# Two-layer mixer trunk with attention, convolution, recurrence, feed-forward and expert layers

A Trainium2 kernel in Tile, and a series of changes to it. Each change is traced through the code, then its result is given.

The kernel streams weight tiles through `raws`, splits each into a high and a low part on ACT and DVE, and multiplies them on PE with three matmul terms. `Flow` sets the written order: each step prepares weights two steps ahead, runs the oldest matmuls, and then runs some closures from a first-in, first-out queue, such as `scores`, `turn` or `k_scale`. Each `mixer` call joins a gated convolution, causal attention and a recurrent scan; a feed-forward layer follows the first and a routed expert layer the second. Semaphores and slots come from the framework, which tracks accesses in the order the code traces them. Inside `tc.manual_schedule(engines={PE})` the PE instructions keep that written order, while other engines may be reordered.

## The inputs

The reference program's inputs, by name, type and shape:

~~~text
x: float32 [1, 256, 1024]
norm_mix: float32 [2, 1024]
w_in: float32 [2, 1024, 7168]
conv_a_w: float32 [2, 3, 512]
wo_a: float32 [2, 512, 1024]
q_norm: float32 [2, 64]
k_norm: float32 [2, 64]
wo_b: float32 [2, 512, 1024]
conv_c_w: float32 [2, 4, 512]
conv_c_b: float32 [2, 512]
rg_w_r: float32 [2, 8, 64, 64]
rg_b_r: float32 [2, 512]
rg_w_i: float32 [2, 8, 64, 64]
rg_b_i: float32 [2, 512]
rg_lambda: float32 [2, 512]
wo_c: float32 [2, 512, 1024]
w_o: float32 [2, 1024, 1024]
norm_ffn: float32 [2, 1024]
ffn_w_gate: float32 [1, 1024, 2816]
ffn_w_up: float32 [1, 1024, 2816]
ffn_w_down: float32 [1, 2816, 1024]
moe_router: float32 [1, 1024, 8]
moe_w_gate: float32 [1, 8, 1024, 3584]
moe_w_up: float32 [1, 8, 1024, 3584]
moe_w_down: float32 [1, 8, 3584, 1024]
~~~

## The kernel

This version passes the check below. Parts that the changes do not touch are left out, as marked.

~~~python
from collections import deque
import numpy as np
import concourse.bass as bass
import concourse.tile as tile
from concourse import mybir
from concourse._compat import with_exitstack
F32 = mybir.dt.float32
FR = mybir.dt.float32r
I32 = mybir.dt.int32
AF = mybir.ActivationFunctionType
OP = mybir.AluOpType
AX = mybir.AxisListType
PSUM = bass.MemoryType.PSUM
P = 128
D = 1024
KT = 8
S = 256
L = 2
NH = 8
NE = 8
F1 = 2816
FT1 = F1 // P
F2 = 3584
NC2 = F2 // 512
EPS = 1e-6
CAP = 128
RAWS = 6
AHEAD = 2
RATE = 1.25
MRATE = 0.34
TURN = 5
K_ID, K_SUT, K_IOTA, K_MASK = 0, 128, 256, 384
K_COS = 640
K_SIN = 896
K_HSEL = 1152
K_TRI = 1154
K_N = 1218
Q_NM = 0
Q_NF = 16
Q_CA = 32
Q_CC = 56
Q_CB = 88
Q_BR = 96
Q_BI = 104
Q_LAM = 112
Q_QK = 120
Q_RT = 128
Q_N = 192
SWAP = list(range(8, 16)) + list(range(8)) + list(range(16, 32))
XA, BA, CA, QQ, KK, VV, XC, GC, GATE = range(9)
def _b(ap, pos, shape):
    return ap.unsqueeze(pos).to_broadcast(shape)
@with_exitstack
def trunk(ctx, tc, xt, cst, par, rgw, w_in, w_br, w_o, f_gu, f_d, m_g, m_u, m_d, out):
    nc = tc.nc
    dve, act, pe = nc.vector, nc.scalar, nc.tensor
    const = ctx.enter_context(tc.tile_pool(name="const", bufs=1))
    state = ctx.enter_context(tc.tile_pool(name="state", bufs=1))
    raws = ctx.enter_context(tc.tile_pool(name="raws", bufs=6))
    parts = ctx.enter_context(tc.tile_pool(name="parts", bufs=3))
    acts = ctx.enter_context(tc.tile_pool(name="acts", bufs=2))
    xs = [state.tile([P, 4, S], F32, tag=f"x{i}", name=f"x{i}") for i in range(2)]
    def xk(k):
        return xs[k // 4][:, k % 4]
    def x2(k):
        return xs[k // 4][:, k % 4:k % 4 + 2]
    par_t = const.tile([P, Q_N], F32, name="par_t")
    cst_t = const.tile([P, K_N], F32, name="cst_t")
    ones = const.tile([P, P], F32, name="ones")
    nc.gpsimd.memset(ones, 1.0)
    act.dma_start(par_t, par)
    for j in range(4):
        nc.sync.dma_start(x2(2 * j), xt[:, 2 * j:2 * j + 2])
    ident = cst_t[:, K_ID:K_ID + P]
    sut = cst_t[:, K_SUT:K_SUT + P]
    iota = cst_t[:, K_IOTA:K_IOTA + P]
    mask = cst_t[:, K_MASK:K_MASK + 256]
    cosT = cst_t[:, K_COS:K_COS + 256]
    sinT = cst_t[:, K_SIN:K_SIN + 256]
    hsel = cst_t[:, K_HSEL:K_HSEL + 2]
    tri = cst_t[:, K_TRI:K_TRI + 64].rearrange("p (a b) -> p a b", a=8)
    router = par_t[:, Q_RT:Q_RT + 64].rearrange("p (k e) -> p k e", k=KT)
    eps_t = const.tile([P, 1], F32, name="eps_t")
    dve.memset(eps_t, EPS)
    act.activation(const.tile([P, 1], F32, name="warm"), eps_t, AF.Square)
    sp2 = const.tile([P, 8], F32, name="sp2")
    sp4 = const.tile([P, 8], F32, name="sp4")
    hb = const.tile([P, 16], F32, name="hb")
    def softplus_consts():
        lam = par_t[:, Q_LAM:Q_LAM + 8]
        dve.tensor_scalar(hb, par_t[:, Q_BR:Q_BR + 16], 0.5, None, OP.mult)
        t = [const.tile([P, 8], F32, name=f"spt{i}") for i in range(5)]
# ... lines 93 to 110 left out
    U, H = 1024, 2048
    def load(raw, src, o, n, pieces=1):
        n = min(n - o, H)
        step = n // pieces
        for i in range(0, n, step):
            nc.sync.dma_start(raw[:, i:i + step], src[:, o + i:o + i + step])
        return raw
    def unit():
        return raws.tile([P, H], F32, tag="raw", name="raw")
    def tiles(src, n, new=unit, pieces=1):
        st = {}
        def get(i):
            o = i * U
            if o % H == 0:
                st["raw"] = load(new(), src, o, n, pieces)
            return split(st["raw"], o % H, min(U, n - o))
        return get
    def split(raw, o, n):
        hi = parts.tile([P, U], FR, tag="whi", name="whi")
        lo = parts.tile([P, U], FR, tag="wlo", name="wlo")
        r = raw[:, o:o + n]
        act.copy(hi[:, :n], r)
        dve.tensor_tensor(lo[:, :n], r, hi[:, :n].bitcast(F32), OP.subtract)
        return hi, lo
    def mm3(ps, wh, wl, at, xh, xl, first, last):
        n = len(xh)
        for k in range(n):
            w = wh[:, (at + k) * P:(at + k + 1) * P]
            pe.matmul(ps, w, xh[k], start=first and k == 0, stop=False)
            pe.matmul(ps, w, xl[k], start=False, stop=False)
        for k in range(n):
            pe.matmul(ps, wl[:, (at + k) * P:(at + k + 1) * P], xh[k], start=False, stop=last and k == n - 1)
    def split_act(hi, lo, src, scale=None):
        if scale is None:
            act.copy(hi, src)
            dve.tensor_tensor(lo, src, hi.bitcast(F32), OP.subtract)
        else:
            act.activation(hi, src, AF.Copy, scale=scale)
            dve.scalar_tensor_tensor(lo, src, scale, hi.bitcast(F32), OP.mult, OP.subtract)
    def two(shape, name):
        t = acts.tile([P, 2] + shape[1:], FR, tag="hx", name=name)
        return t[:, 0], t[:, 1]
    psums = []
    def bank(tag, bufs, name):
        return psums[-1].tile([P, 512], F32, tag=tag, bufs=bufs, name=name)
    def bank2(tag, bufs, name):
        return bank(tag, bufs, name).rearrange("p (a b) -> p a b", a=2)
    class Flow:
        def __init__(self):
            self.ahead = deque()
            self.queue = deque()
            self.lag = []
            self.rate, self.due = 1.0, 0.0
        def push(self, *fs):
            self.queue.extend(fs)
        def soon(self, *fs):
            self.lag.extend(fs)
        def settle(self):
            while self.lag:
                lag, self.lag = self.lag, []
                for f in lag:
                    f()
        def flush(self, n=None):
            while self.queue and (n is None or n > 0):
                self.queue.popleft()()
                n = None if n is None else n - 1
        def until(self, mark):
            while mark not in done:
                self.queue.popleft()()
        def step(self, prep, mm):
            self.ahead.append((prep(), mm))
            if len(self.ahead) > AHEAD:
                self.run()
        def run(self):
            w, mm = self.ahead.popleft()
            lag, self.lag = self.lag, []
            mm(w)
            for f in lag:
                f()
            self.due = min(self.due + self.rate, 3.0)
            self.flush(int(self.due))
            self.due -= int(self.due)
        def end(self):
            while self.ahead:
                self.run()
# ... lines 196 to 217 left out
    class Norm:
        def __init__(self, col):
            self.g = par_t[:, col:col + KT]
            self.xh, self.xl = two([P, KT, S], "xg")
            self.ps = bank("sm", 3, "ps_st")
        def pair(self, j):
            self.split(j)
            self.square(j)
            if j == 3:
                flow.soon(self.sums, self.finish)
        def split(self, j):
            for k in (2 * j, 2 * j + 1):
                split_act(self.xh[:, k], self.xl[:, k], xk(k), self.g[:, k:k + 1])
        def square(self, j):
            sq = acts.tile([P, 2, S], F32, tag="sq", bufs=2, name="sq")
            act.activation(sq, x2(2 * j), AF.Square)
            if j == 0:
                self.sq = sq
            else:
                dve.tensor_tensor(self.sq, self.sq, sq, OP.add)
        def sums(self):
            for b in range(2):
                pe.matmul(self.ps[:, :S], ones, self.sq[:, b], start=b == 0, stop=b == 1)
        def finish(self):
            rstd = acts.tile([P, S], F32, tag="rstd", name="rstd")
            act.activation(rstd, self.ps[:, :S], AF.Sqrt, bias=eps_t, scale=1.0 / D)
            dve.reciprocal(rstd, rstd)
            self.rstd, self._rb = rstd, _b(rstd, 1, [P, 2, S])
        @property
        def rb(self):
            return self._rb
        def raw_parts(self):
            return self.xh, self.xl
        def parts(self):
            return self.hh, self.hl
        def normed(self):
            def one(j):
                def f():
                    if j == 0:
                        self.hh, self.hl = two([P, KT, S], "xn")
                    t = acts.tile([P, 2, S], F32, tag="sq", bufs=2, name="xr")
                    dve.tensor_tensor(t, x2(2 * j), self.rb, OP.mult)
                    for b in range(2):
                        k = 2 * j + b
                        split_act(self.hh[:, k], self.hl[:, k], t[:, b], self.g[:, k:k + 1])
                return f
            return [one(j) for j in range(4)]
    class Norms:
        def __init__(self, col):
            self.col = col
        def pair(self, j):
            if j == 0:
                self.norm = Norm(self.col)
            self.norm.pair(j)
    def mixer(l, norm, mp):
        def t2(name, bufs=2, dt=F32):
            return mp.tile([P, 2, S], dt, tag=name, bufs=bufs, name=name)
        rg_t = mp.tile([P, 2, 4, P], F32, tag="rg", name="rg")
        flow.push(lambda: nc.sync.dma_start(rg_t, rgw[l]))
        late, lateA = [], []
        xc = {}
        xcv = [t2("xcv") for _ in range(2)]
        gl = [t2("gl") for _ in range(2)]
        ccw = par_t[:, Q_CC + 16 * l:Q_CC + 16 * l + 16].rearrange("p (k b) -> p k b", k=4)
        ccb = par_t[:, Q_CB + 4 * l:Q_CB + 4 * l + 4]
        def ev_xc(j, ps):
            if j == 0:
                xc["p"] = mp.tile([P, 4, S + 3], F32, tag="xcp", name="xcp")
                nc.gpsimd.memset(xc["p"][:, :, 0:3], 0.0)
            xcp = xc["p"]
            act.copy(xcp[:, 2 * j:2 * j + 2, 3:S + 3], ps)
            def conv():
                for b in range(2):
                    f = 2 * j + b
                    o = xcv[j][:, b]
                    act.activation(o, xcp[:, f, 3:S + 3], AF.Identity, bias=ccb[:, f:f + 1], scale=ccw[:, 3, f:f + 1])
                    for k in range(3):
                        dve.scalar_tensor_tensor(o, xcp[:, f, k:k + S], ccw[:, k, f:f + 1], o, OP.mult, OP.add)
            late.append(conv)
        def ev_gc(j, ps):
            g = gl[j]
            act.copy(g, ps)
            def gelu():
                w = t2("gt", 3)
                act.activation(w, g, AF.Square, scale=0.044715 ** 0.5)
                dve.scalar_tensor_tensor(w, w, 1.0, g, OP.add, OP.mult)
                act.activation(w, w, AF.Tanh, scale=0.7978845608028654)
                dve.scalar_tensor_tensor(g, w, 1.0, g, OP.add, OP.mult)
            late.append(gelu)
        co = {}
        def recur(j):
            st = {}
            def gates():
                z = [bank2("sm", 3, "ps_z") for _ in range(2)]
                tr, ti = t2("l1", 1), t2("l2", 1)
                for i, t in ((0, tr), (1, ti)):
                    for b in range(2):
                        pe.matmul(z[i][:, b], rg_t[:, i, 2 * j + b], xcv[j][:, b], start=True, stop=True)
                    for b in range(2):
                        c = 8 * i + 4 * l + 2 * j + b
                        act.activation(t[:, b], z[i][:, b], AF.Tanh, bias=hb[:, c:c + 1], scale=0.5)
                st.update(tr=tr, ti=ti)
            def decay():
                tr, ti = st["tr"], st["ti"]
                a, w = t2("l3", 1), t2("l4", 1)
                for b in range(2):
                    f = 4 * l + 2 * j + b
                    act.activation(a[:, b], tr[:, b], AF.Exp, bias=sp4[:, f:f + 1], scale=sp4[:, f:f + 1])
                    act.activation(tr[:, b], tr[:, b], AF.Tanh, bias=sp2[:, f:f + 1], scale=sp2[:, f:f + 1])
                dve.scalar_tensor_tensor(w, a, 1.0, tr, OP.add, OP.mult)
                dve.tensor_scalar(w, w, 0.0, None, OP.min)
                dve.tensor_scalar(a, w, 1.0, None, OP.add)
                dve.scalar_tensor_tensor(w, a, 1.0, w, OP.add, OP.mult)
                dve.scalar_tensor_tensor(ti, ti, 1.0, xcv[j], OP.add, OP.mult)
                act.activation(w, w, AF.Sqrt, scale=-1.0)
                st.update(a=a, w=w)
            def scan():
                a, w, ti, tr = st["a"], st["w"], st["ti"], st["tr"]
                dve.tensor_tensor(ti, ti, w, OP.mult)
                for b in range(2):
                    dve.tensor_tensor_scan(tr[:, b], a[:, b], ti[:, b], 0.0, op0=OP.mult, op1=OP.add)
                dve.scalar_tensor_tensor(ti, gl[j], 0.25, tr, OP.mult, OP.mult)
                if j == 0:
                    co["h"] = mp.tile([P, 4, S], FR, tag="brh", bufs=2, name="ch")
                    co["l"] = mp.tile([P, 4, S], FR, tag="brl", bufs=2, name="cl")
                split_act(co["h"][:, 2 * j:2 * j + 2], co["l"][:, 2 * j:2 * j + 2], ti)
                if j == 1:
                    done.add(f"c{l}")
            return [gates, decay, scan]
        cv = {}
        qk = [[None] * 2 for _ in range(2)]
        ps_st = bank("at", 2, "ps_q")
        ps_s = ps_st[:, 0:32].rearrange("p (i t h) -> p i t h", i=2, t=2)
        def ev_qk(i):
            gain = par_t[:, Q_QK + 4 * l + 2 * i:Q_QK + 4 * l + 2 * i + 2]
            def ev(j, ps):
                sh = t2("gt", 3)
                sq = t2("gt", 3)
                r = mp.tile([P, 2, S], F32, tag=f"qk{i}{j}", name=f"qk{i}{j}")
                act.activation(sq, ps, AF.Square)
                dve.stream_shuffle(sh, ps, SWAP)
                dve.scalar_tensor_tensor(r, ps, gain[:, 0:1], _b(cosT, 1, [P, 2, S]), OP.mult, OP.mult)
                def sums():
                    for b in range(2):
                        for tt in range(2):
                            f = 2 * j + b
                            pe.matmul(ps_s[:, i, tt, 2 * f:2 * f + 2], sq[:, b, tt * P:tt * P + P], hsel, start=True, stop=True)
# ... lines 365 to 369 left out
        rqk = mp.tile([P, 2, 2, 8], F32, tag="rqk", name="rqk")
        rq = rqk[:, 0]
        def qk_stats():
            act.activation(rqk, ps_s, AF.Sqrt, bias=eps_t)
            dve.reciprocal(rqk, rqk)
            kx = mp.tile([P, 2, 8, 64], F32, tag="xcp", name="kx")
            for t in range(2):
                act.copy(kx[:, t], _b(rqk[:, 1, t], 2, [P, 8, 64]))
            cv["kx"] = kx
        def k_scale(j):
            def f():
                pk = bank2("sm", 3, "ps_k")
                for b in range(2):
                    f_ = 2 * j + b
                    for t in range(2):
                        w = cv["kx"][:, t, 2 * f_:2 * f_ + 2].rearrange("p h d -> p (h d)")
                        pe.matmul(pk[:, b, t * P:t * P + P], w, ident, start=True, stop=True)
                dve.tensor_tensor(qk[1][j], qk[1][j], pk, OP.mult)
            return f
        v = mp.tile([P, 2, 512], F32, tag="v", name="v")
        def values():
            st = {}
            get = tiles(w_in[l, VV], 4096)
            def mm(i):
                def f(w):
# ... lines 395 to 404 left out
                                          stop=k == KT - 1 and w is lo)
                    if i == 3:
                        ps, rt = bank("sm", 3, "ps_t"), mp.tile([P, 2], F32, tag="rt", name="rt")
                        for t in range(2):
                            pe.matmul(ps[:, t:t + 1], norm.rstd[:, t * P:t * P + P], ident[:, 0:1], start=True, stop=True)
                        dve.tensor_copy(rt, ps[:, 0:2])
                        for t in range(2):
                            act.activation(v[:, t], st["ps"][t], AF.Copy, scale=rt[:, t:t + 1])
                return f
            for i in range(4):
                flow.step(lambda i=i: get(i), mm(i))
        def ev_xa(j, ps):
            if j == 0:
                cv["xa"] = [t2("xa") for _ in range(2)]
                cv["ua"] = mp.tile([P, 4, S + 2], F32, tag="ua", name="ua")
                nc.gpsimd.memset(cv["ua"][:, :, 0:2], 0.0)
                cv["ah"] = mp.tile([P, 4, S], FR, tag="brh", bufs=2, name="ah")
                cv["al"] = mp.tile([P, 4, S], FR, tag="brl", bufs=2, name="al")
            dve.tensor_tensor(cv["xa"][j], ps, norm.rb, OP.mult)
        caw = par_t[:, Q_CA + 12 * l:Q_CA + 12 * l + 12].rearrange("p (k b) -> p k b", k=3)
        def ev_ca(j, ps):
            ua, xa = cv["ua"], cv["xa"]
            dve.tensor_tensor(ua[:, 2 * j:2 * j + 2, 2:S + 2], xa[j], ps, OP.mult)
            def conv():
                for b in range(2):
                    f = 2 * j + b
                    o = xa[j][:, b]
                    act.activation(o, ua[:, f, 2:S + 2], AF.Copy, scale=caw[:, 2, f:f + 1])
                    for k in range(2):
                        dve.scalar_tensor_tensor(o, ua[:, f, k:k + S], caw[:, k, f:f + 1], o, OP.mult, OP.add)
            def out():
                dve.tensor_tensor(xa[j], xa[j], cv["ba", j], OP.mult)
                split_act(cv["ah"][:, 2 * j:2 * j + 2], cv["al"][:, 2 * j:2 * j + 2], xa[j])
                if j == 1:
                    done.add(f"a{l}")
            lateA.extend([conv, out])
        def ev_ba(j, ps):
            cv["ba", j] = t2(f"l{j + 1}", 1)
            dve.tensor_tensor(cv["ba", j], ps, norm.rb, OP.mult)
        bo = {}
        def pair(f):
            hv = [slice(64 * i, 64 * i + 64) for i in range(2)]
            spans = ((0, slice(0, 128)), (1, slice(128, 384)))
            st = {}
            def scores():
                pss = [bank("at", 2, "ps_s") for _ in range(2)]
                q, k = qk[0][f // 2][:, f % 2], qk[1][f // 2][:, f % 2]
                for i, ps in enumerate(pss):
                    pe.matmul(ps[:, 0:128], q[hv[i], 0:128], k[hv[i], 0:128], start=True, stop=True)
                for i, ps in enumerate(pss):
                    pe.matmul(ps[:, 128:384], q[hv[i], 128:256], k[hv[i]], start=True, stop=True)
                st["sm"] = []
                for i, ps in enumerate(pss):
                    h = 2 * f + i
                    sm = mp.tile([P, 384], F32, tag="sm", bufs=4, name="sm")
                    mx = mp.tile([P, 6], F32, tag="mx", bufs=4, name="mx")
                    for t, sl in spans:
                        dve.tensor_tensor_reduce(sm[:, sl], ps[:, sl], mask[:, 128:256] if t == 0 else mask, rq[:, t, h:h + 1], -3e38,
                                                 OP.add, OP.max, mx[:, t:t + 1])
                    dve.tensor_scalar(mx[:, 0:2], mx[:, 0:2], -0.125, None, OP.mult)
                    for t, sl in spans:
                        act.activation(sm[:, sl], sm[:, sl], AF.Exp, bias=mx[:, t:t + 1], scale=0.125,
                                       accum_out=mx[:, 2 + t:3 + t])
                    dve.reciprocal(mx[:, 4:6], mx[:, 2:4])
                    for t, sl in spans:
                        act.activation(sm[:, sl], sm[:, sl], AF.Copy, scale=mx[:, 4 + t:5 + t])
                    st["sm"].append(sm)
            def turn():
                st["pT"] = []
                for sm in st["sm"]:
                    pt = bank("sm", 3, "ps_pt")
                    for i in range(3):
                        pe.transpose(pt[:, i * P:i * P + P], sm[:, i * P:i * P + P], ident)
                    pT = mp.tile([P, 384], F32, tag="pT", bufs=2, name="pT")
                    act.copy(pT, pt[:, 0:384])
                    st["pT"].append(pT)
            def values():
                po = bank("sm", 3, "ps_o")
                hs = [slice((2 * f + i) * 64, (2 * f + i) * 64 + 64) for i in range(2)]
                for i, pT in enumerate(st["pT"]):
                    pe.matmul(po[hv[i], 0:256], v[:, 0, hs[i]], pT[:, 0:256], start=True, stop=False)
                for i, pT in enumerate(st["pT"]):
                    pe.matmul(po[hv[i], 128:256], v[:, 1, hs[i]], pT[:, 256:384], start=False, stop=True)
                if f == 0:
                    bo["h"] = mp.tile([P, 4, S], FR, tag="brh", bufs=2, name="bh")
                    bo["l"] = mp.tile([P, 4, S], FR, tag="brl", bufs=2, name="bl")
                split_act(bo["h"][:, f], bo["l"][:, f], po[:, 0:256])
                if f == 3:
                    done.add(f"b{l}")
            return scores, turn, values
        mg = mp.tile([P, KT, S], F32, tag="mg", name="mg")
        mo = {}
        def branch(i, n, ys, mark=None):
            sig = {}
            for hf in range(2):
                def ev_g(j, ps):
                    t = t2("gt", 3)
                    act.activation(t, ps, AF.Tanh, scale=0.5)
                    sig[j] = t
                def ev_y(j, ps, hf=hf):
                    q = 4 * hf + 2 * j
                    m = mg[:, q:q + 2]
                    if n == 0:
                        dve.scalar_tensor_tensor(m, sig[j], 1.0, ps, OP.add, OP.mult)
                    else:
                        dve.scalar_tensor_tensor(sig[j], sig[j], 1.0, ps, OP.add, OP.mult)
                        dve.tensor_tensor(m, m, sig[j], OP.add)
                    if n == 2:
                        if q == 0:
# ... lines 514 to 531 left out
        flow.push(hs[0][0], hs[1][0])
        flow.rate = RATE
        blocks(w_in[l, XC], KT, norm.parts, ev_xc)
        flow.push(*lateA)
# ... lines 536 to 549 left out
    def mix_out(l, ms, after, end=True):
        for hf in range(2):
            def ev_o(j, ps, hf=hf):
                q = 4 * hf + 2 * j
                dve.tensor_tensor(x2(q), x2(q), ps, OP.add)
                after(q // 2)
            def ev_1(b, ps, hf=hf):
                k = 4 * hf + b
                dve.tensor_tensor(xk(k), xk(k), ps, OP.add)
                if b % 2 == 1:
                    after(k // 2)
            blocks(w_o[l, hf], KT, ms, ev_o if end else ev_1, single=not end)
        if end:
            flow.end()
    def ffn(norm, after, fp):
        th = fp.tile([P, FT1, S], FR, name="th")
        tl = fp.tile([P, FT1, S], FR, name="tl")
        flow.push(*norm.normed())
        hold = {}
        def ev(c, late):
            def f(j, ps):
                if j == 0:
                    s = fp.tile([P, 2, S], F32, tag="s", bufs=2, name="s")
                    if not late:
                        dve.tensor_tensor(s, ps, norm.rb, OP.mult)
                        act.activation(s, s, AF.Silu)
                    else:
                        act.activation(s, ps, AF.Silu)
                    hold["s"] = s
                else:
                    s = hold["s"]
                    if not late:
                        dve.tensor_tensor(s, s, norm.rb, OP.mult)
                    dve.tensor_tensor(s, s, ps, OP.mult)
                    split_act(th[:, 2 * c:2 * c + 2], tl[:, 2 * c:2 * c + 2], s)
            return f
        for c in range(F1 // 256):
            late = c > 1
            blocks(f_gu[c], KT, norm.parts if late else norm.raw_parts, ev(c, late))
        for m in range(KT):
            st = {}
            get = tiles(f_d[m], FT1 * P)
            def mm(i, m=m, st=st):
                def f(w):
                    hi, lo = w
                    if i == 0:
                        st["ps"] = bank("mm", 3, "ps_d")
                    o, n = 8 * i, min(8, FT1 - 8 * i)
                    mm3(st["ps"][:, :S], hi, lo, 0, [th[:, o + k] for k in range(n)], [tl[:, o + k] for k in range(n)],
                        i == 0, i == 2)
                    if i == 2:
                        dve.tensor_tensor(xk(m), xk(m), st["ps"][:, :S], OP.add)
                        if m % 2 == 1:
                            after(m // 2)
                return f
            for i in range(3):
                flow.step(lambda i=i, get=get: get(i), mm(i))
        flow.end()
    class Moe:
        def __init__(self, ep):
            self.ep = ep
            self.n_raw = 0
            self.x = self.more = None
            self.g = par_t[:, Q_NF + 8:Q_NF + 16]
        def tile(self, shape, name, dt=F32, bufs=1, tag=None):
            return self.ep.tile(shape, dt, tag=tag or name, bufs=bufs, name=name)
        def pair(self, j):
            if j == 0:
                self.acc = self.tile([P, 2, D], "acc")
                self.h2h, self.h2l = two([P, 2, D], "h2")
                self.ps_l = [bank("sm", 3, "ps_l") for _ in range(2)]
                self.ps_v = [bank(t, b, "ps_v") for t, b in (("sm", 3), ("at", 2))]
                self.exact = acts.tile([P, 2, P], FR, tag="rstd", name="exact")
                act.copy(self.exact[:, 0], sut)
                act.copy(self.exact[:, 1], ones)
                self.gr = self.tile([P, KT, 8], "gr")
                dve.tensor_tensor(self.gr, router, _b(self.g, 2, [P, KT, 8]), OP.mult)
            sq = acts.tile([P, 2, S], F32, tag="sq", bufs=2, name="sq")
            if j == 2:
                self.warm = self.tile([P, 1], "warm")
                act.activation(self.warm, eps_t, AF.Sqrt)
            act.activation(sq, x2(2 * j), AF.Square)
            def sums():
                for t in range(2):
                    for k in (2 * j, 2 * j + 1):
                        pe.matmul(self.ps_l[t][:, 0:8], xk(k)[:, t * P:t * P + P], self.gr[:, k], start=k == 0, stop=k == KT - 1)
                if j == 3:
                    self.logits()
            def squares():
                for t in range(2):
                    for k in (2 * j, 2 * j + 1):
                        pe.matmul(self.ps_v[t][:, 0:1], sq[:, k % 2, t * P:t * P + P], ones[:, 0:1], start=k == 0, stop=k == KT - 1)
            def turn():
                ps = bank2(*(("mm", 3) if j < 3 else ("sm", 3)), "ps_tr")
                for t in range(2):
                    for b in range(2):
# ... lines 646 to 649 left out
                def low():
                    dve.tensor_tensor(self.h2l[:, :, c], self.acc[:, :, c], self.h2h[:, :, c].bitcast(F32), OP.subtract)
# ... lines 652 to 656 left out
        def logits(self):
            self.lg = self.tile([P, 2, 8], "lg")
            for t in range(2):
                dve.tensor_copy(self.lg[:, t], self.ps_l[t][:, 0:8])
        def route(self):
            T = self.tile
# ... lines 663 to 666 left out
            sq, sel = acts.tile([P, 2, S], F32, tag="sq", bufs=2, name="gt"), T([P, 2, 8], "sel", FR)
            gt, eq = (sq[:, i, 0:128].rearrange("p (t a b) -> p t a b", t=2, a=8) for i in range(2))
            la, lb = _b(lg, 2, [P, 2, 8, 8]), _b(lg, 3, [P, 2, 8, 8])
            dve.tensor_tensor(gt, la, lb, OP.is_gt)
            dve.tensor_tensor(eq, la, lb, OP.is_equal)
            dve.tensor_tensor(eq, eq, _b(tri, 1, [P, 2, 8, 8]), OP.mult)
            dve.tensor_tensor(gt, gt, eq, OP.add)
            cnt = T([P, 2, 8], "cnt")
            dve.tensor_reduce(cnt, gt, AX.X, OP.add)
            dve.tensor_scalar(sel, cnt, 1.5, None, OP.is_lt)
            ps_r = bank("sm", 3, "ps_r")
            pe.matmul(ps_r[:, 0:16], self.exact[:, 0], sel.rearrange("p t e -> p (t e)"), start=True, stop=False)
            pe.matmul(ps_r[:, 8:16], self.exact[:, 1], sel[:, 0], start=False, stop=True)
# ... lines 680 to 684 left out
        def weigh(self):
            T = self.tile
            lg, sel, rt = self.lg, self.sel, self.rt
            dve.reciprocal(rt, rt)
            ps_n, cmax = bank("sm", 2, "ps_n"), T([P, 1], "cmax")
            pe.matmul(ps_n[:, 0:8], ones, sel[:, 0], start=True, stop=False)
            pe.matmul(ps_n[:, 0:8], ones, sel[:, 1], start=False, stop=True)
# ... lines 692 to 709 left out
        def places(self, p, rk):
            oh = self.tile([P, 2, 2, P], "oh", FR)
            shape = [P, 2, 2, P]
            dve.tensor_tensor(oh, iota.unsqueeze(1).unsqueeze(1).to_broadcast(shape), _b(rk[:, :, 2 * p:2 * p + 2], 3, shape), OP.is_equal)
            return oh
        def gather(self, p, oh, tag, bufs):
            if self.x is None:
                self.x = self.tile([P, 2, 3, KT, P], "x_e", FR)
# ... lines 718 to 720 left out
                def one(f=f):
                    if f:
                        evac(f - 1)
                    if f < KT:
                        hold[f] = bank2(tag, bufs, "ps_x")[:, 0]
                        for i, src in enumerate((self.h2h, self.h2l)):
                            for t in range(2):
                                pe.matmul(hold[f], src[:, t, f * P:f * P + P], oh[:, t].rearrange("p e s -> p (e s)"),
                                          start=i + t == 0, stop=i + t == 2)
                fs.append(one)
            def evac(f):
                ps = hold[f].rearrange("p (e s) -> p e s", e=2)
                split_act(x[:, 0, :, f], x[:, 1, :, f], ps, self.g[:, f:f + 1])
            return x, fs
        def slots(self, p, oh):
            ps = bank("sm", 2, "ps_rs")
            for e in range(2):
                for t in range(2):
                    pe.matmul(ps[:, 2 * e:2 * e + 2], oh[:, t, e].bitcast(F32), self.rc[:, t, 2 * p + e], start=t == 0, stop=t == 1)
            rs = self.tile([P, 2, 2], "rs", bufs=2)
            dve.tensor_copy(rs, ps[:, 0:4].rearrange("p (e i) -> p e i", e=2))
            return rs
        def back(self, e, oh):
            ps = bank("sm", 2, "ps_c")
            for t in range(2):
                pe.transpose(ps[:, t * P:t * P + P], oh[:, t, e % 2].bitcast(F32), ident)
            ct = acts.tile([P, S], FR, tag="rstd", name="ct")
            act.copy(ct, ps[:, 0:S])
            return ct
        def unit(self):
            r = self.n_raw % (8 + RAWS)
            self.n_raw += 1
            if 2 <= r < 2 + RAWS:
                return self.ep.tile([P, H], F32, tag="raw", bufs=RAWS, name="raw")
            if r < 6 + RAWS:
                return unit()
            if self.more is None:
                self.more = acts.tile([P, 2, H], F32, tag="hx", name="more")
            return self.more[:, r - 6 - RAWS]
        def experts(self, rk, first):
            st = {}
            rk = rk or (lambda: self.rk)
            def gate_up(e, c, i, later=False):
# ... lines 764 to 766 left out
                def mm(n):
                    def f(w):
# ... lines 769 to 778 left out
                        if n == 3:
                            rs = st["rs", e // 2][:, e % 2, 0:1]
                            if i == 0:
                                s = acts.tile([P, 512], F32, tag="sq", bufs=2, name="s")
# ... lines 783 to 793 left out
            def turn(e, c):
                s = st["s", e, c]
                ps = bank("sm", 2, "ps_tt")
                for i in range(4):
                    pe.transpose(ps[:, i * P:i * P + P], s[:, i * P:i * P + P], ident)
                if (e, c) == seq[-1]:
                    t = raws.tile([P, 2, 512], FR, tag="raw", name="t")
                else:
                    t = state.tile([P, 2, 512], FR, tag="x1", name="t")
                split_act(t[:, 0], t[:, 1], ps)
                st["t", e, c] = t
            def down(e, c):
                get = tiles(m_d[e, c], 4096, self.unit, 2 if (e, c) == seq[-1] else 1)
                def mm(n):
                    def f(w):
# ... lines 809 to 819 left out
                        if z:
                            end = (e, c) == seq[-1]
                            pool, tag = (raws, "raw") if end and q else (state, "x0")
                            ys = pool.tile([P, 2, 512], FR, tag=tag, name="y")
                            split_act(ys[:, 0], ys[:, 1], y, st["rs", e // 2][:, e % 2, 1:2])
# ... lines 825 to 831 left out
            def combine(e, ys, q, t):
                def f():
                    ps = bank(*(("gu", 4) if e == NE - 1 else ("sm", 2)), "ps_cb")
                    for i in range(2):
                        pe.matmul(ps, st["ct", e][:, t * P:t * P + P], ys[:, i], start=i == 0, stop=i == 1)
                    c = slice(q * 512, q * 512 + 512)
                    a = self.acc[:, t, c]
                    dve.tensor_tensor(a, a, ps, OP.add)
                    if e == NE - 1:
                        nc.sync.dma_start(out[t * P:t * P + P, c], a)
                return f
            def begin(p, oh=None, tag="sm", bufs=2):
                def f():
                    o = self.places(p, rk()) if oh is None else oh
                    st["x", p], fs = self.gather(p, o, tag, bufs)
                    flow.queue.extendleft(reversed(fs + [lambda: st.update({("rs", p): self.slots(p, o), ("oh", p): o})]))
                return f
            flow.rate = 1.0
            seq = [(e, c) for e in range(NE) for c in range(NC2)]
            def start():
                if first:
                    begin(0, self.oh0, "gu", 4)()
                    flow.flush(KT + 1)
                    flow.queue.extendleft((lambda: None, self.weigh))
                else:
                    begin(0)()
                    flow.flush()
            def rest():
                for n, (e, c) in enumerate(seq):
                    todo = (gate_up(e, c, 0, True) if n else head[AHEAD:]) + gate_up(e, c, 1, True)
                    for i, f in enumerate(todo):
                        f()
                        if n and i == TURN:
                            turn(*seq[n - 1])
                    if n:
                        down(*seq[n - 1])
                    else:
                        flow.rate = MRATE
                    if c == 2:
                        flow.push(lambda e=e: st.update({("ct", e): self.back(e, st["oh", e // 2])}))
                    if c == 3 and e % 2 == 1 and e + 1 < NE:
                        flow.push(begin(e // 2 + 1))
                turn(*seq[-1])
                down(*seq[-1])
                flow.end()
                flow.settle()
                flow.flush()
            head = gate_up(0, 0, 0, True)
            for i in range(AHEAD):
                head[i]()
            return start, rest
    PE, DVE, ACT = mybir.EngineType.PE, mybir.EngineType.DVE, mybir.EngineType.Activation
    with tc.tile_pool(name="psA", bufs=1, space=PSUM) as ps:
        psums.append(ps)
        norm = Norm(Q_NM)
        for j in range(4):
            norm.split(j)
        flow.soon(*[lambda j=j: norm.square(j) for j in range(4)], norm.sums, norm.finish)
        flow.push(lambda: nc.sync.dma_start(cst_t, cst))
        with tc.manual_schedule(engines={PE}), tc.tile_pool(name="mix0", bufs=1) as pool:
            ms = mixer(0, norm, pool)
        nxt = Norms(Q_NF)
        mix_out(0, ms, nxt.pair)
        norm = nxt.norm
        nxt = Norms(Q_NM + 8)
        with tc.manual_schedule(engines={PE}), tc.tile_pool(name="ffn", bufs=1) as pool:
            ffn(norm, nxt.pair, pool)
        with tc.manual_schedule(engines={PE}), tc.tile_pool(name="mix1", bufs=1) as pool:
            ms = mixer(1, nxt.norm, pool)
        ep = ctx.enter_context(tc.tile_pool(name="moe", bufs=1))
        m = Moe(ep)
        mix_out(1, ms, m.pair, False)
        start, rest = m.experts(None, True)
        flow.settle()
        flow.flush()
        m.route()
    with tc.tile_pool(name="psB", bufs=1, space=PSUM) as ps:
        psums.append(ps)
        start()
        with tc.manual_schedule(engines={PE, DVE, ACT}):
            rest()
        rk2 = m.tile([P, 2, 8], "rk2")
        dve.tensor_scalar(rk2, m.rk, float(-CAP), None, OP.add)
        most = nc.values_load(m.cint[0:1, 0:1], min_val=0, max_val=S)
        with tc.If(most > CAP):
            start, rest = m.experts(lambda: rk2, False)
            start()
            rest()
def _consts():
    c = np.zeros((P, K_N), np.float32)
    p = np.arange(P)
    c[:, K_ID:K_ID + P] = np.eye(P)
    d = p % 64
    c[:, K_SUT:K_SUT + P] = p[:, None] < p[None, :]
    c[:, K_IOTA:K_IOTA + P] = p[None, :] + 1
    c[:, K_MASK + P:K_MASK + 2 * P] = np.where(p[None, :] <= p[:, None], 0.0, -1e30)
    inv = np.float32(500000.0) ** (-np.arange(0, 16, 2, dtype=np.float32) / np.float32(16))
    ang = np.arange(S, dtype=np.float32)[None, :] * inv.astype(np.float32)[:, None]
    cos, sin = np.cos(ang), np.sin(ang)
    c[:, K_COS:K_COS + S] = 1.0
    for m in range(P):
        if d[m] < 16:
            c[m, K_COS:K_COS + S] = cos[d[m] % 8]
            c[m, K_SIN:K_SIN + S] = sin[d[m] % 8] * (-1.0 if d[m] < 8 else 1.0)
    c[:, K_HSEL] = (p < 64) / 64.0
    c[:, K_HSEL + 1] = (p >= 64) / 64.0
    e = np.arange(8)
    c[:, K_TRI:K_TRI + 64] = (e[None, :] < e[:, None]).reshape(1, 64)
    return c
def _feat(a, n):
    a = np.asarray(a)
    a = a.reshape(a.shape[:-1] + (n, P))
    return np.moveaxis(a, -1, 0).reshape(P, -1)
def _layout(i):
    i = {k: np.asarray(v) for k, v in i.items()}
    d = np.arange(64)
    partner = np.where(d < 8, d + 8, np.where(d < 16, d - 8, d))
    qk = []
    for l in range(L):
        for g in (i["q_norm"][l], i["k_norm"][l]):
            qk += [np.tile(g, 2), np.tile(g[partner], 2)]
    par = np.concatenate([
# ... lines 954 to 961 left out
    def cols(w, width):
        k, n = w.shape[-2:]
        w = w.reshape(w.shape[:-2] + (k // P, P, n // width, width))
        m = w.ndim
        return w.transpose(tuple(range(m - 4)) + (m - 2, m - 3, m - 4, m - 1))
    def fixed(w):
        c = cols(w, P)
        s = c.shape
        c = c.reshape(s[:-4] + (s[-4] // 4, 4) + s[-3:])
        c = np.moveaxis(c, -4, -3)
        return c.reshape(c.shape[:-3] + (-1,))
# ... lines 973 to 984 left out
def kernel(**inputs):
    import concourse.bacc as bacc
    from concourse.bass_utils import run_bass_kernel_spmd
    arrays = {f"in_{k}": v for k, v in _layout(inputs).items()}
    nc = bacc.Bacc("TRN2", target_bir_lowering=False, num_devices=1)
    args = [nc.dram_tensor(k, a.shape, mybir.dt.from_np(a.dtype), kind="ExternalInput").ap() for k, a in arrays.items()]
    args.append(nc.dram_tensor("out_0_dram", (S, D), F32, kind="ExternalOutput").ap())
    with tile.TileContext(nc) as tc:
        trunk(tc, *args)
    r = run_bass_kernel_spmd(nc, [arrays], core_ids=[0])
    return r.results[0]["out_0_dram"].reshape(1, S, D)
~~~

## The check

Each version is built for the chip and then run in the instruction-level simulator with its race detector on. The run must end, and the outputs must be finite and agree with the reference within bounds. A version can fail by a data race (a PSUM bank conflict among them), a semaphore race, a deadlock, NaN or inf, wrong values, a read of memory that it has not written, or a refusal by the build. The simulator fills memory that was never written with NaN and refuses most reads of bytes that still belong to an earlier tile. Tile gives a tile its slot at its first write; tiles of one tag take their slots in the order in which the code first writes them, while other ready work may be reordered; a deadlock over slots is found when the kernel is built.

## Change 1, to the kernel above

~~~diff
--- before.py
+++ after.py
@@ -275,16 +275,13 @@
         rg_t = mp.tile([P, 2, 4, P], F32, tag="rg", name="rg")
         flow.push(lambda: nc.sync.dma_start(rg_t, rgw[l]))
         late, lateA = [], []
-        xc = {}
+        xcp = mp.tile([P, 4, S + 3], F32, tag="xcp", name="xcp")
+        nc.gpsimd.memset(xcp[:, :, 0:3], 0.0)
         xcv = [t2("xcv") for _ in range(2)]
         gl = [t2("gl") for _ in range(2)]
         ccw = par_t[:, Q_CC + 16 * l:Q_CC + 16 * l + 16].rearrange("p (k b) -> p k b", k=4)
         ccb = par_t[:, Q_CB + 4 * l:Q_CB + 4 * l + 4]
         def ev_xc(j, ps):
-            if j == 0:
-                xc["p"] = mp.tile([P, 4, S + 3], F32, tag="xcp", name="xcp")
-                nc.gpsimd.memset(xc["p"][:, :, 0:3], 0.0)
-            xcp = xc["p"]
             act.copy(xcp[:, 2 * j:2 * j + 2, 3:S + 3], ps)
             def conv():
                 for b in range(2):
@@ -456,7 +453,7 @@
                 st["sm"] = []
                 for i, ps in enumerate(pss):
                     h = 2 * f + i
-                    sm = mp.tile([P, 384], F32, tag="sm", bufs=4, name="sm")
+                    sm = mp.tile([P, 384], F32, tag="sm", bufs=2, name="sm")
                     mx = mp.tile([P, 6], F32, tag="mx", bufs=4, name="mx")
                     for t, sl in spans:
                         dve.tensor_tensor_reduce(sm[:, sl], ps[:, sl], mask[:, 128:256] if t == 0 else mask, rq[:, t, h:h + 1], -3e38,
~~~

The change creates and clears `xcp` at the start of `mixer` instead of in the first `ev_xc` call, and gives tag `sm` of the mixer pool two slots instead of four. Two things are to be checked: whether the `at` banks `ps_s` and the two `sm` slots are freed in PE program order, and whether `xcp` and `kx` can each get the one `xcp` slot in PE program order.

`scores` fills two `at` banks, and DVE reduces move them into two `sm` tiles. A bank is free after its reduces, an `sm` slot after the three transposes in `turn`. `scores` reads `qk[1]`, which `k_scale` first multiplies by `pk`, so no bank `ps_s` and no `sm` slot is taken before the `ps_k` matmuls of that `k_scale` are done. The smaller tag cannot decide ahead of them.

The `memset` of `xcp` is now the first write under tag `xcp`, and the pool has `bufs=1`. The tile is released after both `ev_xc` copies and the 16 reads of the two `conv` calls, hence after the XC matmuls. `kx` must wait for that release. The eight `ps_k` matmuls read `kx`, and two `scores` closures that need their product are pushed before `blocks(w_in[l, XC], KT, norm.parts, ev_xc)`.

In written PE order the XC matmuls wait for `ps_k`, `ps_k` for `kx`, `kx` for the slot of `xcp`, and `xcp` for the XC matmuls. Behind the stopped PE the three `whi` slots stay held, so the splits and then the loads stop as well.

Verdict: it deadlocks.

Result: the version deadlocked.

~~~text
DeadlockException: Deadlock detected!
Tile kx_941 (needed by I-942, InstTensorCopy from kernel.py::374) is waiting for a slot of tag 'xcp' of pool 'mix0' (bufs=1); all of that tag's slots are held by xcp_115.
Tile whi_1016 (needed by I-1018, InstTensorCopy from kernel.py::132) is waiting for a slot of tag 'whi' (without tag= or offset=, a tile's tag is its name) of pool 'parts' (bufs=3); all of that tag's slots are held by whi_910, whi_944, whi_981.
Tile raw_1497 (needed by I-1498, InstDMACopy from kernel.py::116) is waiting for a slot of tag 'raw' (without tag= or offset=, a tile's tag is its name) of pool 'raws' (bufs=6); all of that tag's slots are held by raw_1097, raw_1166, raw_1235, raw_1315, raw_1419, raw_979.
If the tiles on a line above must be live at the same time, raise bufs= for their tag or give some of them another tag.
[cut]
~~~

## Change 2, to the kernel above

~~~diff
--- before.py
+++ after.py
@@ -888,7 +888,7 @@
             norm.split(j)
         flow.soon(*[lambda j=j: norm.square(j) for j in range(4)], norm.sums, norm.finish)
         flow.push(lambda: nc.sync.dma_start(cst_t, cst))
-        with tc.manual_schedule(engines={PE}), tc.tile_pool(name="mix0", bufs=1) as pool:
+        with tc.tile_pool(name="mix0", bufs=1) as pool:
             ms = mixer(0, norm, pool)
         nxt = Norms(Q_NF)
         mix_out(0, ms, nxt.pair)
@@ -896,7 +896,7 @@
         nxt = Norms(Q_NM + 8)
         with tc.manual_schedule(engines={PE}), tc.tile_pool(name="ffn", bufs=1) as pool:
             ffn(norm, nxt.pair, pool)
-        with tc.manual_schedule(engines={PE}), tc.tile_pool(name="mix1", bufs=1) as pool:
+        with tc.tile_pool(name="mix1", bufs=1) as pool:
             ms = mixer(1, nxt.norm, pool)
         ep = ctx.enter_context(tc.tile_pool(name="moe", bufs=1))
         m = Moe(ep)
~~~

The change drops `tc.manual_schedule(engines={PE})` around both `mixer` calls, so the scheduler orders the PE work there. Two things are to be checked: whether matmuls that share a PSUM bank, such as those into `po` and `ps_s`, keep an order that gives right sums, and whether every slot of the tags `sm`, `at`, `gt` and `xcp` is freed for its next tile.

`values` sends four matmuls into `po`. Those with `start=True` write `po[hv[i], 0:256]` and those with `start=False` write `po[hv[i], 128:256]`, so each of the latter overlaps one of the former, and accesses to one bank of a tile are kept in traced order. The Trainium skill's page "PSUM — Partial Sum Buffer" limits a clear to the quadrants written; `hv[0]` is partitions 0 to 63 and `hv[1]` 64 to 127, so neither start clears the other half. In `ps_s`, 16 matmuls with `start=True, stop=True` each fill two columns of their own. A clear removes bits, not data, and nothing accumulates there, so the sums are right.

`flow` still traces every closure in the same sequence, so `sm`, `at`, `gt` and `xcp` hand out slots in the same order. Only PE-order edges disappear. The printed kernel passes, so the order in which it was built meets all remaining edges. At any point the earliest unissued instruction of that order has its producers and the releases it needs behind it, and no later tile can hold its slot. Work can always proceed.

Verdict: it passes the check.

Result: the version passed the check.

## Change 3, on top of change 2

This one passes the check and is taken as given; a later change starts from it.

~~~diff
--- before.py
+++ after.py
@@ -275,16 +275,13 @@
         rg_t = mp.tile([P, 2, 4, P], F32, tag="rg", name="rg")
         flow.push(lambda: nc.sync.dma_start(rg_t, rgw[l]))
         late, lateA = [], []
-        xc = {}
+        xcp = mp.tile([P, 4, S + 3], F32, tag="xcp", name="xcp")
+        nc.gpsimd.memset(xcp[:, :, 0:3], 0.0)
         xcv = [t2("xcv") for _ in range(2)]
         gl = [t2("gl") for _ in range(2)]
         ccw = par_t[:, Q_CC + 16 * l:Q_CC + 16 * l + 16].rearrange("p (k b) -> p k b", k=4)
         ccb = par_t[:, Q_CB + 4 * l:Q_CB + 4 * l + 4]
         def ev_xc(j, ps):
-            if j == 0:
-                xc["p"] = mp.tile([P, 4, S + 3], F32, tag="xcp", name="xcp")
-                nc.gpsimd.memset(xc["p"][:, :, 0:3], 0.0)
-            xcp = xc["p"]
             act.copy(xcp[:, 2 * j:2 * j + 2, 3:S + 3], ps)
             def conv():
                 for b in range(2):
~~~

## Change 4, on top of change 2

~~~diff
--- before.py
+++ after.py
@@ -888,7 +888,7 @@
             norm.split(j)
         flow.soon(*[lambda j=j: norm.square(j) for j in range(4)], norm.sums, norm.finish)
         flow.push(lambda: nc.sync.dma_start(cst_t, cst))
-        with tc.tile_pool(name="mix0", bufs=1) as pool:
+        with tc.manual_schedule(engines={PE}), tc.tile_pool(name="mix0", bufs=1) as pool:
             ms = mixer(0, norm, pool)
         nxt = Norms(Q_NF)
         mix_out(0, ms, nxt.pair)
~~~

The change puts `tc.manual_schedule(engines={PE})` back around the first `mixer` call and leaves the second to the scheduler. Two things are to be checked: whether the written PE order in `mix0` lets every slot of `xcp`, `sm` and `at` be freed for its next tile, and whether scheduler-ordered PE work in `mix1` keeps the matmuls into shared PSUM banks in a correct order.

In `mix0`, `qk_stats` writes `kx`, and the two `k_scale` calls read it with eight matmuls that need nothing from XC. `scores` reads their product, and two `scores` closures are pushed before the XC block whose `ev_xc` first writes `xcp`. The slot therefore passes from `kx` to `xcp`. The `ps_st` bank of `at` is freed by the `Sqrt` in `qk_stats`; the `ps_s` banks are freed by reduces, and four `sm` slots take pairs 0 and 1 without any `turn`. Source and PE order of this mixer equal those of the printed kernel, which passes.

In `mix1` the traced order also equals the printed kernel's, and only PE-order edges are missing, so the order in which that kernel was built still meets every remaining data and slot edge. The earliest unissued instruction of that order can always go. For the banks, overlapping writes such as the `start=True` and `start=False` pairs in `po` stay in traced order. By the Trainium skill's PSUM page a clear leaves data in place, so the single-matmul columns of `ps_s` keep their values. Both mixers finish with right sums.

Verdict: it passes the check.

Result: the version passed the check.

## Change 5, on top of change 2

~~~diff
--- before.py
+++ after.py
@@ -896,7 +896,7 @@
         nxt = Norms(Q_NM + 8)
         with tc.manual_schedule(engines={PE}), tc.tile_pool(name="ffn", bufs=1) as pool:
             ffn(norm, nxt.pair, pool)
-        with tc.tile_pool(name="mix1", bufs=1) as pool:
+        with tc.manual_schedule(engines={PE}), tc.tile_pool(name="mix1", bufs=1) as pool:
             ms = mixer(1, nxt.norm, pool)
         ep = ctx.enter_context(tc.tile_pool(name="moe", bufs=1))
         m = Moe(ep)
~~~

The change puts `tc.manual_schedule(engines={PE})` back around the second `mixer` call and leaves the first to the scheduler. Two things are to be checked: whether scheduler-ordered PE work in `mix0` lets the `kx` and `xcp` tiles pass through their one slot, and whether the written PE order in `mix1` finds each PSUM bank of `sm` and `at` free when its next tile needs it.

In `mix0` the code writes `kx` in `qk_stats` ahead of `xcp` in `ev_xc`, and tiles of one tag are first written in code order, so the scheduler cannot give `xcp` the slot first. `kx` depends on `rqk`, hence on the 16 matmuls into `ps_s`. Its readers are the eight `ps_k` matmuls, none of which uses an XC result. An XC matmul may move ahead, but slots of `whi` and of the banks are also given in code order, so it takes none that an earlier tile still needs. `kx` is read and released, and `xcp` follows.

In `mix1` PE keeps the written order. The banks of `sm` are emptied by ACT or DVE: `norm.ps` by the `Sqrt` in `finish`, `ps_t` by `dve.tensor_copy`, `pk` by the multiply in `k_scale`, `z` by `Tanh`, `pt` by `act.copy`, `po` by `split_act`. In `at`, the `ps_st` bank is emptied by the `Sqrt` and the `ps_s` banks of `scores` by the reduces. Source and PE order here are the printed kernel's, which passes; in `mix0` only PE-order edges are missing. Each bank is free when its next tile's turn comes.

Verdict: it passes the check.

Result: the version passed the check.

## Change 6, on top of change 3

~~~diff
--- before.py
+++ after.py
@@ -26,7 +26,7 @@
 CAP = 128
 RAWS = 6
 AHEAD = 2
-RATE = 1.25
+RATE = 1.75
 MRATE = 0.34
 TURN = 5
 K_ID, K_SUT, K_IOTA, K_MASK = 0, 128, 256, 384
@@ -295,7 +295,7 @@
             g = gl[j]
             act.copy(g, ps)
             def gelu():
-                w = t2("gt", 3)
+                w = t2("gw", 1)
                 act.activation(w, g, AF.Square, scale=0.044715 ** 0.5)
                 dve.scalar_tensor_tensor(w, w, 1.0, g, OP.add, OP.mult)
                 act.activation(w, w, AF.Tanh, scale=0.7978845608028654)
@@ -453,7 +453,7 @@
                 st["sm"] = []
                 for i, ps in enumerate(pss):
                     h = 2 * f + i
-                    sm = mp.tile([P, 384], F32, tag="sm", bufs=4, name="sm")
+                    sm = mp.tile([P, 384], F32, tag="sm", bufs=2, name="sm")
                     mx = mp.tile([P, 6], F32, tag="mx", bufs=4, name="mx")
                     for t, sl in spans:
                         dve.tensor_tensor_reduce(sm[:, sl], ps[:, sl], mask[:, 128:256] if t == 0 else mask, rq[:, t, h:h + 1], -3e38,
@@ -885,7 +885,7 @@
             norm.split(j)
         flow.soon(*[lambda j=j: norm.square(j) for j in range(4)], norm.sums, norm.finish)
         flow.push(lambda: nc.sync.dma_start(cst_t, cst))
-        with tc.tile_pool(name="mix0", bufs=1) as pool:
+        with tc.manual_schedule(engines={PE}), tc.tile_pool(name="mix0", bufs=1) as pool:
             ms = mixer(0, norm, pool)
         nxt = Norms(Q_NF)
         mix_out(0, ms, nxt.pair)
@@ -893,7 +893,7 @@
         nxt = Norms(Q_NM + 8)
         with tc.manual_schedule(engines={PE}), tc.tile_pool(name="ffn", bufs=1) as pool:
             ffn(norm, nxt.pair, pool)
-        with tc.tile_pool(name="mix1", bufs=1) as pool:
+        with tc.manual_schedule(engines={PE}), tc.tile_pool(name="mix1", bufs=1) as pool:
             ms = mixer(1, nxt.norm, pool)
         ep = ctx.enter_context(tc.tile_pool(name="moe", bufs=1))
         m = Moe(ep)
~~~

The change raises `RATE` to 1.75, moves the `gelu` scratch to a one-slot tag `gw`, gives tag `sm` two slots, and restores manual PE order around both `mixer` calls. Two things are to be checked: whether `xcp` and `kx` can share the one `xcp` slot in PE program order, and whether `scores` and `turn`, as queued at this rate, free `sm` slots and `at` banks in time.

The `memset` at the start of `mixer` makes `xcp` the first tile under tag `xcp`, whose pool has `bufs=1`. The tile is released only after two `ev_xc` copies and 16 `conv` reads, so after the XC matmuls. `kx` needs the same slot, and the eight `ps_k` matmuls read `kx`. Two `scores` closures that use their product are pushed before the XC block, and the queue is served with `popleft`. `RATE` is set after that push; a larger value only drains the queue sooner, so `ps_k` stays ahead of XC. With PE back in written order, XC waits for `ps_k`, `ps_k` for `kx`, `kx` for the slot of `xcp`, and `xcp` for XC. The circle is closed; the three `whi` slots behind it stay held.

`scores` reads `qk[1]` after the multiply by `pk`, so PE reaches neither `scores` nor `turn`, and no `sm` slot or `ps_s` bank comes into question. Tag `gw` is used by ACT and DVE alone. It adds 2048 bytes per partition where `sm` gives back 3072. The build stops at `kx`.

Verdict: it deadlocks.

Result: the version deadlocked.

~~~text
DeadlockException: Deadlock detected!
Tile kx_941 (needed by I-942, InstTensorCopy from kernel.py::374) is waiting for a slot of tag 'xcp' of pool 'mix0' (bufs=1); all of that tag's slots are held by xcp_115.
Tile whi_1068 (needed by I-1070, InstTensorCopy from kernel.py::132) is waiting for a slot of tag 'whi' (without tag= or offset=, a tile's tag is its name) of pool 'parts' (bufs=3); all of that tag's slots are held by whi_910, whi_944, whi_987.
Tile raw_1535 (needed by I-1536, InstDMACopy from kernel.py::116) is waiting for a slot of tag 'raw' (without tag= or offset=, a tile's tag is its name) of pool 'raws' (bufs=6); all of that tag's slots are held by raw_1097, raw_1172, raw_1235, raw_1324, raw_1436, raw_985.
If the tiles on a line above must be live at the same time, raise bufs= for their tag or give some of them another tag.
[cut]
~~~
